# A change to a kernel

A Trainium2 kernel in raw Bass. Each change is traced through the code before it is run; then its result is given, and at the end why.

## The inputs

From the reference program:

~~~python
D_MODEL = 2048
BATCH = 1
SEQ = 256
DEPTH = 1
EPS = 1e-6
HEAD_DIM = 128
GLA_HEADS = 4
GLA_DK = 64
GLA_DV = 128
GLA_GATE_RANK = 16
GLA_TAU = 16.0
GLA_CHUNK = 64
DIL_HEADS = 12
DIL_PATTERNS = ((128, 1), (512, 4), (2048, 16))
ROPE_THETA = 500000.0
ROPE_DIM = HEAD_DIM // 4
MASK_VALUE = -1e30
PEER_HEADS = 8
PEER_NKEYS = 128
PEER_NEXPERTS = PEER_NKEYS * PEER_NKEYS
PEER_QDIM = 256
PEER_TOPK = 16
PEER_TOKEN_BLOCK = 128
GLA_QK_W = GLA_HEADS * GLA_DK
GLA_V_W = GLA_HEADS * GLA_DV
DIL_W = DIL_HEADS * HEAD_DIM
MIX_W = GLA_V_W + DIL_W
IN_SPLITS = (GLA_QK_W, GLA_QK_W, GLA_V_W, GLA_GATE_RANK, GLA_GATE_RANK, GLA_V_W, DIL_W, DIL_W, DIL_W)
IN_W = sum(IN_SPLITS)
MEM_LEN = 256
MIX_W_2 = D_MODEL
LRU_W = MIX_W_2 // 4
LRU_BLOCKS = 4
LRU_CONV = 4
LRU_C = 8.0
ML_W = 3 * MIX_W_2 // 8
ML_HEADS = 4
ML_DH = ML_W // ML_HEADS
ML_QKV_BLOCK = 4
ML_CONV = 4
ML_CHUNK = 128
MO_W = MIX_W_2 - LRU_W - ML_W
MO_HEADS = 6
MO_DH = MO_W // MO_HEADS
MOBA_BLOCK = 256
XA_DH = 128
def setup_inputs(seed=0):
    out = dict(first_inputs(seed))
    for name, value in second_inputs(seed + 1).items():
        if name != "x":
            out[name + "_2"] = value
    return out
def setup_inputs(seed=0):
    import zlib
    import numpy as np
    out = dict(_drawn_inputs(seed))
    spreads = {}
    factors = {'gla_bias_f': 2.737,
     'gla_out_g': 3.418,
     'q_norm_g': 5.546,
     'k_norm_g': 5.154,
     'mix_norm_g_2': 2.759,
     'lru_conv_b_2': 2.798,
     'lru_ba_2': 23.104,
     'lru_bx_2': 8.0,
     'ml_conv_b_2': 5.744,
     'ml_bi_2': 64.0,
     'ml_norm_g_2': 8.0,
     'xa_norm_g_2': 8.0,
     'mem_norm_g_2': 8.0,
     'final_norm_g_2': 7.48}
    for name, (base, spread) in spreads.items():
        noise = np.random.default_rng([zlib.crc32(name.encode()), seed]).standard_normal(out[name].shape)
        drawn = base * np.exp(spread * noise) if base else spread * noise
        out[name] = jnp.asarray(drawn.astype(out[name].dtype))
    for name, factor in factors.items():
        out[name] = (out[name] * factor).astype(out[name].dtype)
    return out
~~~

## The kernel

This version passes the check below. Parts that the changes do not touch are left out, as marked.

~~~python
import math
from contextlib import ExitStack
import numpy as np
import concourse.bass as bass
from concourse import mybir
F32 = mybir.dt.float32
F32R = mybir.dt.float32r
U32 = mybir.dt.uint32
I32 = mybir.dt.int32
ALU = mybir.AluOpType
ACT = mybir.ActivationFunctionType
AX = mybir.AxisListType
P = 128
D = 2048
T = 256
NT = T // P
KC = D // P
EPS = 1e-6
LN_EPS = 1e-5
NEG = -1e30
GLA_H, GLA_DK, GLA_DV, GLA_RANK, GLA_CHUNK, GLA_TAU = 4, 64, 128, 16, 64, 16.0
DIL_H, HD = 12, 128
ROPE = 32
HALF = ROPE // 2
PATTERNS = ((128, 1), (512, 4), (2048, 16))
PEER_H, PEER_K, PEER_TOP = 8, 128, 16
LRU_W, ML_W, MO_W = 512, 768, 768
# ... lines 28 to 50 left out
    count = sum(((np.abs(q // d - k // d) <= w // (2 * d)) & (q % d == k % d)).astype(int) for w, d in PATTERNS)
# ... lines 52 to 65 left out
    return np.ascontiguousarray(b.reshape(MO_H, NT, P, T).transpose(2, 0, 1, 3), dtype=np.float32).reshape(P, -1)
def pack(parts):
    at, n = {}, 0
    for name, a in parts.items():
        at[name] = (n, a.shape[1])
        n += a.shape[1]
    return np.ascontiguousarray(np.concatenate(list(parts.values()), axis=1)), at
def shaped(ap, *dims):
    if len(dims) == 1:
        return ap
    names = "abcd"[:len(dims)]
    return ap.rearrange(f"p ({' '.join(names)}) -> p {' '.join(names)}", **dict(zip(names, dims)))
GATE_M = 72
FIRST_CONSTS = P + 5 * KC
class Area:
    def __init__(self, *aps):
        self.aps = list(aps)
        self.used = [0] * len(aps)
    def take(self, *dims, parts=P):
        n = int(np.prod(dims))
        for i, ap in enumerate(self.aps):
            if self.used[i] + n <= ap.shape[1]:
                at = self.used[i]
                self.used[i] += n
                return shaped(ap[0:parts, at:at + n], *dims)
        raise ValueError(f"no room for {dims}")
class Chain:
    def __init__(self, eng, sem, count=0):
        self.eng, self.sem, self.count = eng, sem, count
# ... lines 95 to 98 left out
class Program:
    def __init__(self, nc, ctx, ins, out, where):
        self.nc, self.ctx, self.ins, self.out, self.where = nc, ctx, ins, out, where
        self.chunks = self.used = self.groups = 0
# ... lines 103 to 110 left out
        self.act_r = self.rounded("act_r", KC * T)
        self.mix_t = self.sb("mix_t", KC * T)
        self.mix_r = self.rounded("mix_r", KC * T)
# ... lines 114 to 118 left out
        self.sums = self.sb("sums", NT * 4 + 2)
        self.work = self.sb("work", 6144)
        self.work_r = self.rounded("work_r", 6144)
        self.banks = [ctx.enter_context(nc.psum_tensor(f"bank{i}", [P, 512], F32)) for i in range(8)]
        self.x3 = shaped(self.x[:, :], NT, D)
        self.act3 = shaped(self.act_t[:, :], KC, T)
# ... lines 125 to 130 left out
        self.squared, self.square_count = self.lasting_sem("squared"), 0
# ... lines 132 to 138 left out
    def sb(self, name, n):
        return self.ctx.enter_context(self.nc.sbuf_tensor(name, [P, n], F32))
    def rounded(self, name, n):
        return self.nc.alloc_sbuf_tensor_at(name, [P, n], F32R, offset=self.nc.sbuf_base - 4 * n)
    def lasting_sem(self, name):
        return self.ctx.enter_context(self.nc.semaphore(name))
    def sem(self, name):
        self.stage_sems.append(self.nc.alloc_semaphore(name=name))
        return self.stage_sems[-1]
# ... lines 148 to 152 left out
            def _(pool):
                for a in starts:
                    b = a
                    while b in nums:
                        b += 1
                    pool.sem_clear(range(a, b))
# ... lines 159 to 162 left out
        at = NT * 4
        act.activation(self.sums[:, at:at + 1], self.c("ones")[:, 0:1], ACT.Sqrt)
    def load_exp(self, act):
        at = NT * 4 + 1
        act.activation(self.sums[:, at:at + 1], self.c("ones")[:, 0:1], ACT.Exp)
    def c(self, name, *dims):
        at, n = self.where[name]
        return shaped(self.const[:, at:at + n], *(dims or (n,)))
DEEP = 2
SLOTS = 16 // DEEP
PER_TICK = 4 // DEEP
AHEAD = 3
class Job:
    def __init__(self, w, kind, dest, act, m=P, keep=None, add=False, deep=None):
        self.w, self.kind, self.dest, self.act, self.m, self.add = w, kind, dest, act, m, add
        self.keep = keep or m
        self.blocks, _, _, self.cols = w.shape
        self.groups = self.cols // m if kind == "feat" else NT
        self.deep = deep or DEEP
        self.chunks = KC // self.deep
        self.add_waits = ()
        self.taken_beside = self.squared_beside = False
        self.scale = None
        if kind == "fold":
            self.blocks, self.chunks = 4, 4 // self.deep
# ... lines 188 to 191 left out
class Chunk:
    def __init__(self, job, b, s):
        self.job, self.b, self.s = job, b, s
        self.opening, self.completing = s == 0, s == job.chunks - 1
        self.needs = []
class Stream:
    def __init__(self, k, order, banks=range(8), late_banks=None):
        self.k, self.chunks, self.taken, self.started = k, [], {}, 0
        open_blocks, turn = {}, 0
# ... lines 201 to 226 left out
    def at(self, job, b, s=0):
        return next(p for p, c in enumerate(self.chunks) if c.job is job and c.b == b and c.s == s)
    def load(self, sp, p):
        c = self.chunks[p]
        if c.load_wait is not None:
            sp.wait_ge(*c.load_wait)
        src = c.job.w[0] if c.job.kind == "fold" else c.job.w[c.b]
        deep = c.job.deep
        at = deep * (c.b * c.job.chunks + c.s if c.job.kind == "fold" else c.s)
# ... lines 236 to 243 stand in the diff
        self.load, self.scalar, self.vector, self.tensor, self.pool = [], [], [], [], []
    def runner(self, eng, programs):
# ... lines 246 to 255 left out
def project(k, stream, name, splits=(), upcoming=None, beside=None, junk=None):
    nc = k.nc
    beside = beside or Beside()
    chunks = stream.chunks
    act_high, act_low = k.sem(name + "_act_high"), k.sem(name + "_act_low")
    plain = lambda ap: ap.bitcast(F32)
    def high(c):
        return k.pieces_r[:, SLOTS + c.slot, 0:c.job.deep * c.job.cols]
    def low(c):
# ... lines 265 to 272 left out
    def split_high(act, n):
        src, hi, lo = splits[n]
        act.activation(hi, src, ACT.Copy).then_inc(act_high, 1)
    def split_low(dve, n):
        src, hi, lo = splits[n]
# ... lines 278 to 300 left out
    with nc.Block() as block:
        @block.sync
        def _(sp):
            at, rest = beside.runner(sp, beside.load)
            for p in range(len(chunks)):
                at_tick(at, p - AHEAD * PER_TICK)
                if p >= stream.started:
                    stream.load(sp, p)
            rest(len(chunks) // PER_TICK - AHEAD)
            if upcoming is not None:
                upcoming.start(sp)
        if beside.pool:
            @block.gpsimd
            def _(pool):
                at, rest = beside.runner(pool, beside.pool)
                rest(0)
# ... lines 317 to 357 left out
        def _(pe):
            at, rest = beside.runner(pe, beside.tensor)
            for p, c in enumerate(chunks):
# ... lines 361 to 367 left out
                for q in range(job.deep):
                    if q % 4 == 0 and q // 4 < len(parts_at(p)):
                        pe.wait_ge(act_low, parts_at(p)[q // 4] + 1)
                    for g, i in enumerate(c.banks):
                        if c.opening and q == 0 and c.bank_waits[g] is not None:
# ... lines 373 to 383 left out
                        if q == job.deep - 1 and c.completing:
                            m.then_inc(k.group_done, 1)
# ... lines 386 to 448 stand in the diff
        self.h3 = shaped(h[:, 0:NT * H_W], NT, H_W)
        self.gd_t = h[0:32, NT * H_W:NT * H_W + T]
        area = Area(h[:, NT * H_W + T:])
# ... lines 452 to 456 left out
        self.ms1, self.sd1, self.rstd1 = (area.take(NT) for _ in range(3))
        area = Area(x[:, :])
# ... lines 459 to 462 left out
        area = Area(w[:, :])
        self.keep = area.take(2, NT, GLA_H, P)
# ... lines 465 to 467 left out
        self.turned = shaped(w[:, 0:2048], 2 * DIL_G, T)
# ... lines 469 to 471 left out
        self.mix_r, self.act_r = shaped(k.mix_r[:, :], KC, T), shaped(k.act_r[:, :], KC, T)
        area = Area(w[:, 5120:5632])
        self.ms, self.sd = area.take(NT), area.take(NT)
# ... lines 475 to 480 left out
def norm1_beside(k, mem, beside, stream, name="norm1"):
    B, gain, ins = k.banks, k.c("norm1_g"), k.ins
    x_hi, x_lo = shaped(k.mix_r[:, :], KC, T), shaped(k.act_r[:, :], KC, T)
    junk = shaped(k.h[:, 0:NT * D], NT, 4, 512)
    ident_in, const_in, x_turned, x_high, x_low, squared_act, squared_dve, own, meaned, rooted, inverted = (
# ... lines 486 to 493 left out
    def load(sp):
        yield -AHEAD
        sp.dma_start(k.const[:, 0:FIRST_CONSTS], ins["consts"][:, 0:FIRST_CONSTS]).then_inc(ident_in, 16)
        for b in range(4):
            if b == 2:
                yield TICKS[b]
            sp.dma_start(k.x3[:, :, cols(b)], x_rows[:, :, cols(b)]).then_inc(x_in[b], 16)
        yield -AHEAD + 4
        sp.dma_start(k.const[:, FIRST_CONSTS:], ins["consts"][:, FIRST_CONSTS:]).then_inc(const_in, 16)
# ... lines 503 to 558 left out
        stream.chunks[n].needs = [(x_low, KC // 2 * (n + 1))]
    return const_in
def gla_beside(k, mem, beside, const_in, gates_in, qk_in, v_in, r_in, name="gla"):
    ins, B = k.ins, dict(zip(range(4, 8), k.banks[4:8]))
    h3, gd_t, up, bias, out_g = mem.h3, mem.gd_t, mem.up, mem.bias, mem.out_g
    la, tmp, grow, k_end, keep, q_t, k_t = mem.la, mem.tmp, mem.grow, mem.k_end, mem.keep, mem.q_t, mem.k_t
    state, decay, stats = mem.state, mem.decay, mem.stats
    q_in, k_in, y = grow, la, tmp
    S = lambda n: k.sem(f"{name}_{n}")
    arrived, cleared, summed = S("arrived"), S("cleared"), S("summed")
    logits, sized, exped, logged = (S(n) for n in ("logits", "sized", "exped", "logged"))
    la_ready, sums, tails, tails_out, exp_done, dec_done, q_done, k_done, ke_done = (S(n) for n in (
        "la_ready", "sums", "tails", "tails_out", "exp_done", "dec_done", "q_done", "k_done", "ke_done"))
    q_turned, q_out, k_turned, k_out, scores, kept, incs, states, o_done, o_sq, o_ms, o_sd, y_done, silu_done, y_turned, y_high, y_low = (
        S(n) for n in ("q_turned", "q_out", "k_turned", "k_out", "scores", "kept", "incs", "states", "o_done",
                       "o_sq", "o_ms", "o_sd", "y_done", "silu_done", "y_turned", "y_high", "y_low"))
# ... lines 575 to 581 left out
    def load(sp):
        yield 0
        sp.dma_start(up, ins["gla_up"]).then_inc(arrived, 16)
        sp.dma_start(bias, ins["gla_rows"][:, 0:512]).then_inc(arrived, 16)
        sp.dma_start(out_g, ins["gla_rows"][:, 512:1024]).then_inc(arrived, 16)
# ... lines 587 to 615 left out
        for bank, src, turned in ((4, q_in, q_turned), (6, k_in, k_turned)):
# ... lines 617 to 808 left out
DIL_G = 4
# ... lines 810 to 813 left out
def rotate_beside(k, mem, beside, blocks_in, name="rotate"):
    h3, gains, ss, sd, rs, rot = mem.h3, mem.gains, mem.qk_ss, mem.qk_sd, mem.qk_rs, mem.rot
    arrived, squared, meaned, rooted, rotated = (k.sem(f"{name}_{n}") for n in ("arrived", "squared", "meaned", "rooted", "rotated"))
    cos, sin = k.c("cos", NT, HALF), k.c("sin", NT, HALF)
    at = lambda n: (H_QD, H_KD)[n % 2] + n // 2 * 512
    def load(sp):
        yield 0
        sp.dma_start(gains, shaped(k.ins["qk_gain"], 2, HD)).then_inc(arrived, 16)
    def scalar(act):
        for n, tick in enumerate(QK_TICKS):
            yield tick
            act.wait_ge(*blocks_in[n])
            for i in range(QK_HEADS):
                t, j = divmod(i, DIL_G)
                act.activation(mem.qk_junk[:, i, :], h3[:, t, at(n) + j * HD:at(n) + (j + 1) * HD], ACT.Square,
                               accum_out=ss[:, n, i:i + 1]).then_inc(squared, 1)
            act.wait_ge(meaned, n + 1)
            act.activation(sd[:, n, :], rs[:, n, :], ACT.Sqrt).then_inc(rooted, 1)
# ... lines 832 to 860 left out
def dilated_beside(k, mem, beside, rotated, v_in, gla_low, in_ended, name="dilated"):
# ... lines 862 to 864 left out
    S = lambda n: k.sem(f"{name}_{n}")
    qk_turned, qk_taken, scored, biased, topped, exped, inverted, divided, turned, taken, mixed, stored, high, low = (S(n) for n in (
        "qk_turned", "qk_taken", "scored", "biased", "topped", "exped", "inverted", "divided", "turned", "taken", "mixed",
        "stored", "high", "low"))
    flat = lambda ap: ap.rearrange("p a b -> p (a b)")
    at = lambda n: (H_QD, H_KD)[n % 2] + n // 2 * 512
    GROUPS = DIL_H // DIL_G
    LAST = DIL_H - DIL_G
# ... lines 873 to 1001 left out
def norm2_beside(k, mem, beside, stream, out1, rstd, name="norm2"):
    B, gain = k.banks, k.c("norm2_g")
    turned, taken_act, taken_dve, own, meaned, rooted, inverted = (k.sem(f"{name}_{n}") for n in (
        "turned", "taken_act", "taken_dve", "own", "meaned", "rooted", "inverted"))
# ... lines 1006 to 1020 left out
    def scalar(act):
        for b, tick in enumerate(TICKS):
            yield tick
            if b == 3:
                act.wait_ge(meaned, 1)
                act.activation(mem.sd, mem.ms, ACT.Sqrt).then_inc(rooted, 1)
            act.wait_ge(turned, 2 * b + 1)
            for kc in (4 * b, 4 * b + 1):
                act.activation(k.act3[:, kc, :], turn_at(kc), ACT.Copy, scale=gain[:, kc:kc + 1]).then_inc(taken_act, 1)
# ... lines 1030 to 1045 left out
def first_block(k, from_act, residual, rstd):
    ins = k.ins
    mem = FirstMemory(k)
    gates = Job(ins["w_in_gates"], "feat", lambda b, g: mem.gd_t, from_act, m=GATE_M, keep=32, deep=KC // 2)
# ... lines 1050 to 1053 left out
        at = slice(n * s, n * s + n)
        return (mem.gla_hi[:, at, :], mem.gla_lo[:, at, :]) if at.start < GLA_H else (mem.out_hi(at), mem.out_lo(at))
    gla.scale = dil.scale = mem.rstd1
    out1 = Job(ins["w_out"], "tok", residual, mixed, add=True)
    order = [c for job in (gates, gla, dil) for c in job.in_order()] + out1.in_pairs()
    stream = Stream(k, order, banks=range(4), late_banks={(id(out1), 2): (4, 5), (id(out1), 3): (6, 7)})
    beside = Beside()
    const_in = norm1_beside(k, mem, beside, stream)
    gla_turned, gla_low = gla_beside(k, mem, beside, const_in, stream.out(gates, 0), *(stream.out(gla, b) for b in range(3)))
    squared, rotated = rotate_beside(k, mem, beside, [stream.out(dil, 3 * g + c) for g in range(DIL_H // DIL_G) for c in range(2)])
    last = stream.chunks[stream.at(dil, dil.blocks - 1, dil.chunks - 1)]
    low, stored = dilated_beside(k, mem, beside, rotated, [stream.out(dil, 3 * g + 2) for g in range(DIL_H // DIL_G)], gla_low,
                         (k.group_done, last.before + NT))
    x_back = k.sem("x_back")
    query_in = [k.sem(f"query_in{i}") for i in range(3)]
    keys_in, gain_in = k.sem("keys_in"), k.sem("gain_in")
    def load(sp):
# ... lines 1071 to 1085 left out
        stream.chunks[stream.at(out1, 0, s)].needs = [need]
# ... lines 1087 to 1098 left out
def query_piece(k, room, kc):
    half = KC // 2
    if room < 2:
        at = k.h[:, room * 4096 + kc // half * 2048:room * 4096 + kc // half * 2048 + 2048]
    else:
        at = k.h[:, 10240:12288] if kc >= half else k.mem_kv[:, :]
    return shaped(at, half, 2 * PEER_K)
def load_query(sp, k, head, loaded):
    w = k.ins["w_query"][head] if head < PEER_H else k.ins["xa_wkv"][head - PEER_H]
    room, _ = query_room(head)
# ... lines 1109 to 1115 stand in the diff
    query_there = lambda head: (query_in[query_room(head)[0]], 32 * query_room(head)[1])
    keys = shaped(k.h[:, 8192:10240], 2 * PEER_H, PEER_K)
    gain = k.h[:, 10240:12288]
    q_t = shaped(k.h[:, 12288:13312], 2, 2, T)
    xn = shaped(k.mix_t[:, :], NT, D)
# ... lines 1121 to 1125 left out
    mem = shaped(k.h[:, 8192:12288], NT, D)
    act_rows = shaped(k.act_t[:, :], NT, D)
    area = Area(k.work[:, :])
# ... lines 1129 to 1133 left out
    diag = area.take(2, P)
    coef = area.take(2, K)
    gates = area.take(2, K)
# ... lines 1137 to 1147 left out
    low, total, inv = area.take(2, 1), area.take(2, 1), area.take(2, 1)
    dots = area.take(2, K)
    gelu = area.take(2, K)
    S = lambda n: k.sem(f"{name}_{n}")
    query_done, query_out, scored, stored, staged_done = S("query_done"), S("query_out"), S("scored"), S("stored"), S("staged")
    first_query, first_out, first_scored, first_staged = (S(n) for n in ("first_query", "first_out", "first_scored", "first_staged"))
    selected, gated, gates_ready, own, act_own = (S(n) for n in ("selected", "gated", "gates_ready", "own", "act_own"))
    dotted, added, diag_ready, acc_out, gained = (S(n) for n in ("dotted", "added", "diag_ready", "acc_out", "gained"))
# ... lines 1156 to 1161 stand in the diff
            sp.wait_ge(gained, NT)
            load_query(sp, k, 2, query_in)
            for head in range(3, PEER_H):
                sp.wait_ge(query_done, query_before(head) + 1)
                load_query(sp, k, head, query_in)
            sp.wait_ge(scored, PEER_H)
            sp.dma_start(mem, ins["mem"].rearrange("(t p) d -> p t d", p=P)).then_inc(mem_in, 16)
# ... lines 1169 to 1174 stand in the diff
                bank = B[4 + p]
                if parts[0] == 0:
                    pe.wait_ge(*query_there(head))
                    if of_memory:
                        pe.wait_ge(query_out, head - 1)
                        pe.wait_ge(mem_out, TURNS)
# ... lines 1181 to 1230 left out
            pe.wait_ge(keys_in, 16)
            first_score(0)
            first_tokens(1, 0, B[5][:, 0:P], range(6, KC)).then_inc(first_query, 1)
# ... lines 1234 to 1244 left out
            for n in range(UNITS):
                for j in range(K):
                    if n < PEER_H - 2:
                        query(n + 2, n % 2, [j])
                    if n == PEER_H + 1 and j % 2 == 0:
# ... lines 1250 to 1255 stand in the diff
        @block.scalar
        def _(act):
            flat = lambda a: a.rearrange("p a b -> p (a b)")
            step = Chain(act, act_own)
            def take_query(head, p):
                act.wait_ge(query_done, head + 1)
                act.activation(flat(q_t[:, p, :, :]), B[4 + p][:, :], ACT.Copy).then_inc(query_out, 1)
            def stage(n, p):
                if n >= 2:
                    act.wait_ge(selected, n - 1)
                if n < PEER_H:
                    act.wait_ge(scored, n + 1)
                    act.activation(flat(staged[:, p, :, :]), B[6 + p][:, 0:256], ACT.Copy, scale=rstd[:, 0:1]).then_inc(staged_done, 1)
                    act.activation(later[:, n, :], B[6 + p][:, 256:512], ACT.Copy, scale=rstd[:, 1:2]).then_inc(stored, 1)
# ... lines 1270 to 1272 left out
                act.activation(flat(staged[:, p, :, :]), later[:, n - PEER_H, :], ACT.Copy).then_inc(staged_done, 1)
# ... lines 1274 to 1297 left out
            for c in range(2):
                act.wait_ge(first_scored, c + 1)
                act.activation(staged[:, 0, c, :], B[6 + c][:, 0:PEER_K], ACT.Copy, scale=rstd[:, 0:1]).then_inc(staged_done if c else first_staged, 1)
            act.wait_ge(query_done, 1)
            act.activation(q_t[:, 0, :, P:2 * P], shaped(B[0][:, 0:2 * P], 2, P), ACT.Copy).then_inc(query_out, 1)
            act.wait_ge(scored, 1)
            act.activation(later[:, 0, :], B[1][:, 0:2 * PEER_K], ACT.Copy, scale=rstd[:, 1:2]).then_inc(stored, 1)
            take_query(1, 1)
            gate(0, 0)
            for n in range(UNITS):
# ... lines 1308 to 1310 left out
                for j in range(K):
                    weigh(n, j)
                    if n == PEER_H - 1 and j == 4:
                        act.wait_ge(mem_in, 16)
                        for t in range(NT):
                            act.activation(act_rows[:, t, :], mem[:, t, :], ACT.Square, accum_out=mem_ms[:, t:t + 1]).then_inc(mem_squared, 1)
                    if n == PEER_H and j == 4:
                        act.wait_ge(mem_meaned, 1)
# ... lines 1319 to 1324 stand in the diff
                        for e in range(2):
                            kc = 2 * g + e
                            m = act.activation(k.act3[:, kc, :], B[4 + g % 4][:, e * T:(e + 1) * T], ACT.Copy,
                                               scale=k.c("mem_g")[:, kc:kc + 1])
                        m.then_inc(mem_out, 1)
# ... lines 1330 to 1335 left out
        def _(pool):
            for n in range(UNITS):
                pool.wait_ge(selected, n + 1)
                for j in range(K):
                    d = n * K + j
                    if d >= DEPTH:
                        pool.wait_ge(added, d - DEPTH + 1)
                    pool.nop(nofuse=True)
                    pool.indirect_dma_start(slots[:, d % DEPTH, :, :].rearrange("p a b -> p (a b)"), None, ins["peer_rows"],
                                            bass.IndirectOffsetOnAxis(ap=rows[:, n % 2, j:j + 1], axis=0)) \
                        .then_inc(row_in[d % DEPTH], 16)
        @block.vector
        def _(dve):
# ... lines 1349 to 1398 left out
            def take_sums(t):
                dve.wait_ge(added, (t + 1) * PEER_H * K)
                for c in range(4):
                    dst = k.x3[:, t, c * 512:(c + 1) * 512]
                    dve.tensor_tensor(dst, B[c][:, :], dst, ALU.add).then_inc(acc_out, 1)
# ... lines 1404 to 1406 left out
            for n in range(UNITS):
                p, t = n % 2, n // PEER_H
                pieces = select(n + 1, 1 - p) if n + 1 < UNITS else iter(())
                for j in range(K):
# ... lines 1411 to 1416 left out
                    if n == PEER_H - 1 and j == 12:
                        dve.wait_ge(mem_squared, NT)
                        dve.tensor_scalar(mem_rstd, mem_ms, 1.0 / D, EPS, ALU.mult, ALU.add).then_inc(mem_meaned, 1)
                    if n == PEER_H and j == 12:
                        dve.wait_ge(mem_rooted, 1)
                        dve.reciprocal(mem_ms, mem_sd).then_inc(mem_own, 1)
# ... lines 1423 to 1433 stand in the diff
def conv(dve, step, out, x, w, b, chunks, done):
    for c in chunks:
# ... lines 1436 to 1445 left out
class SecondMemory:
    def __init__(self, k):
# ... lines 1448 to 1451 left out
        area = Area(x[:, :])
        self.xc, self.gate_i, self.a, self.th = (area.take(CH, T) for _ in range(4))
        area = Area(w[:, :])
# ... lines 1455 to 1465 left out
        self.gates_t = area.take(T, parts=8)
# ... lines 1467 to 1482 left out
        self.oz = shaped(h[:, S_ML_OZ:S_ML_OZ + NT * 2 * ML_W], NT, 2 * ML_W)
# ... lines 1484 to 1508 left out
    def load(sp):
        yield 0
        sp.dma_start(par, ins["lru_cols"]).then_inc(arrived, 16)
        sp.dma_start(wa, ins["lru_wa"]).then_inc(arrived, 16)
        sp.dma_start(wx, ins["lru_wx"]).then_inc(arrived, 16)
# ... lines 1514 to 1553 left out
    def tensor(pe):
        yield 9
        pe.wait_ge(conv_done, 2)
        pe.wait_ge(arrived, 48)
        pe.wait_ge(sums_out, 1)
        for c in range(CH):
            for g, w in enumerate((wa, wx)):
                m = pe.matmul(B[c][:, g * T:(g + 1) * T], w[:, c, :], xc[:, c, :], start=True, stop=True)
            m.then_inc(gates_in, 1)
# ... lines 1563 to 1620 left out
    def load(sp):
        yield 0
        sp.dma_start(mem.ml_cols, ins["ml_cols"]).then_inc(arrived, 16)
        sp.dma_start(blk_w, ins["ml_qkv"]).then_inc(arrived, 16)
        sp.dma_start(bias, ins["ml_rows"][:, 0:8]).then_inc(arrived, 16)
        yield 18
        sp.wait_ge(lru_gates_out, 8)
        sp.dma_start(norm_g, ins["ml_rows"][:, 8:8 + ML_W]).then_inc(norm_in, 16)
# ... lines 1629 to 1988 left out
    def scalar(act):
        yield 47
        act.wait_ge(lru_done, 1)
        act.wait_ge(num_free, 3)
        act.activation(mem.lru_hi, mem.lru_z, ACT.Copy).then_inc(high, 1)
    def vector(dve):
        yield 47
        dve.wait_ge(high, 1)
        dve.tensor_tensor(mem.lru_lo, mem.lru_z, mem.lru_hi.bitcast(F32), ALU.subtract).then_inc(low, 1)
# ... lines 1998 to 2011 left out
    def load(sp):
        for h in range(MO_H):
            yield 44 + h
            sp.wait_ge(ml_done, NT)
            sp.dma_start(flat(alibi[:, h, :, :]), ins["alibi"][:, h * NT * T:(h + 1) * NT * T]).then_inc(arrived, 16)
# ... lines 2017 to 2115 left out
def residual_beside(k, beside, away, ml_done, back):
    def load(sp):
        for i in range(8):
            yield 50 + i
            sp.wait_ge(ml_done, NT)
            at = slice(i * 512, (i + 1) * 512)
            sp.dma_start(k.x[:, at], away[:, at]).then_inc(back, 16)
    beside.load.append(load)
def last_norm(k, gain, arrived, name="final"):
# ... lines 2125 to 2127 left out
    ms, sd, inv = area.take(NT), area.take(NT), area.take(NT)
    meaned, rooted, own, done, stored = (k.sem(f"{name}_{n}") for n in ("meaned", "rooted", "own", "done", "stored"))
    parts = [(t, slice(e * D // 2, (e + 1) * D // 2)) for t in range(NT) for e in range(2)]
    with nc.Block() as block:
        @block.sync
        def _(sp):
            for n, (t, cols) in enumerate(parts):
                sp.wait_ge(done, n + 1)
                sp.dma_start(k.out[t * P:(t + 1) * P, cols], y[:, t, cols]).then_inc(stored, 16)
            sp.wait_ge(stored, 16 * len(parts))
        @block.scalar
        def _(act):
            act.wait_ge(meaned, 1)
            act.activation(sd, inv, ACT.Sqrt).then_inc(rooted, 1)
        @block.vector
        def _(dve):
            dve.wait_ge(k.squared, k.square_count)
            dve.tensor_reduce(ms, k.sums3, AX.X, ALU.add).then_inc(own, 1)
            dve.wait_ge(own, 1)
            dve.tensor_scalar(inv, ms, 1.0 / D, EPS, ALU.mult, ALU.add).then_inc(meaned, 1)
            dve.wait_ge(rooted, 1)
            dve.reciprocal(inv, sd).then_inc(own, 1)
            dve.wait_ge(own, 2)
            dve.wait_ge(arrived, 16)
            for t, cols in parts:
                dve.scalar_tensor_tensor(y[:, t, cols], k.x3[:, t, cols], inv[:, t:t + 1], gain[:, cols], ALU.mult, ALU.mult).then_inc(done, 1)
def build(nc, ins, out, where):
    with ExitStack() as ctx:
        k = Program(nc, ctx, ins, out, where)
# ... lines 2157 to 2169 stand in the diff
        area = Area(k.h[:, S_SPARE + 64:S_ML_U])
        self.ms, self.sd, self.scale = (area.take(NT) for _ in range(3))
        self.top, self.den = area.take(XA_H, NT), area.take(2, XA_H, NT)
        self.q = shaped(k.h[:, 0:XA_H * T], XA_H, T)
        self.s_sb, self.p_sb, self.pt_sb = mem.mo_s, mem.mo_p, mem.mo_pt
        self.junk = shaped(k.h[:, S_MO_Q + MO_H * T:S_MO_Q + MO_H * T + NT * D], NT, 4, 512)
        self.hi = shaped(k.h_r[:, S_MO_V:S_MO_V + XA_H * T], XA_H, T)
        self.lo = shaped(k.h_r[:, S_MO_V - XA_H * T - 1024:S_MO_V - 1024], XA_H, T)
        self.gain = k.work[:, 512:512 + D]
def memory_beside(k, room, beside, stream, out2, mem_q, mem_out, name="xa"):
# ... lines 2180 to 2183 left out
    gain = k.c("xa_g")
    s_sb, p_sb, pt_sb, top, den = room.s_sb, room.p_sb, room.pt_sb, room.top, room.den
    S = lambda n: k.sem(f"{name}_{n}")
    x_turned, x_high, x_low, squared, summed, meaned, rooted, inverted, scale_done = (S(n) for n in (
        "x_turned", "x_high", "x_low", "squared", "summed", "meaned", "rooted", "inverted", "scale_done"))
    scored, biased, topped, exped, inv_done, divided, turned, taken, mixed, high, low, gain_in = (S(n) for n in (
# ... lines 2190 to 2196 left out
    def load(sp):
        yield at(4)
        last = stream.chunks[stream.at(out2, 3, out2.chunks - 1)]
        sp.wait_ge(k.group_done, last.before + NT)
        sp.dma_start(room.gain, k.ins["final_row"]).then_inc(gain_in, 16)
# ... lines 2202 to 2217 left out
        def turn(h):
            pe.wait_ge(divided, 2 * h + 2)
            if h >= 1:
                pe.wait_ge(taken, h)
            for t in range(NT):
                for s in range(NT):
                    m = pe.transpose(B[6][:, s * T + t * P:s * T + (t + 1) * P], p_sb[:, h % 2, t, s * P:(s + 1) * P], k.c("ident"))
            m.then_inc(turned, 1)
# ... lines 2226 to 2274 left out
        def take(h):
            act.wait_ge(turned, h + 1)
            if h >= 2:
                act.wait_ge(mixed, h - 1)
            act.activation(flat(pt_sb[:, h % 2, :, :]), B[6][:, :], ACT.Copy).then_inc(taken, 1)
# ... lines 2280 to 2380 left out
    beside.load.append(load)
    beside.tensor.append(tensor)
    beside.scalar.append(scalar)
    beside.vector.append(vector)
# ... lines 2385 to 2400 stand in the diff
            return mem.lru_hi[:, at, :], mem.lru_lo[:, at, :]
        at = slice(at.start - 4, at.stop - 4)
        return mem.rest_hi[:, at, :], mem.rest_lo[:, at, :]
    out2 = Job(ins["w_out_2"], "tok", residual, mixed, add=True)
    out2.squared_beside = True
    room = MemoryRoom(k, mem)
    mem_q = Job(ins["xa_wq"], "feat", lambda b, g: room.q[:, b, :], from_act, deep=KC // 2)
    mem_q.taken_beside = True
    mem_out = Job(ins["xa_wo"], "fold", residual, lambda s, n: (room.hi[:, n * s:n * s + n, :], room.lo[:, n * s:n * s + n, :]), add=True)
    order = [c for job in (gates, lru, ml_u, ml_oz, mo_v, mo) for c in job.in_order()] + out2.in_pairs()
    order += [(mem_q, h, s) for h, s in ((0, 0), (1, 0), (0, 1), (1, 1), (2, 0), (2, 1), (3, 0), (3, 1))]
# ... lines 2412 to 2422 stand in the diff
                                             stream.out(ml_oz, 2), lru_gates_out, a_done)
    lru_low = lru_split_beside(k, mem, beside, lru_done, num_free)
    mo_low = moba_beside(k, mem, beside, *([stream.out(mo, 3 * n + i) for n in range(2)] for i in range(3)), stream.out(mo_v, 1),
                         ml_done, ml_low)
    residual_beside(k, beside, away, ml_done, back)
    for e in range(2):
        for s, needs in enumerate(([(lru_low, 1)], [(ml_low, 2)], [(ml_low, 3), (mo_low, 1)], [(mo_low, 2)])):
# ... lines 2430 to 2436 stand in the diff
def blocks_of(w, cols):
    kk, n = w.shape
# ... lines 2439 to 2445 left out
def lay_out(i):
# ... lines 2447 to 2471 left out
    half = MO_W // 2
    mo = [cut(n) for n in (7, 8, 10)]
# ... lines 2474 to 2498 left out
def kernel(**inputs):
# ... lines 2500 to 2503 left out
    ins = {name: nc.dram_tensor(f"in_{name}_dram", a.shape, mybir.dt.from_np(a.dtype), kind="ExternalInput").ap()
# ... lines 2505 to 2509 left out
~~~

## The check

Each version is built for the chip and then run in the instruction-level simulator with its race detector on. The run must end, and the outputs must be finite and agree with the reference within bounds. A version can fail by a data race, a semaphore race, a deadlock, NaN or inf, wrong values, a read of memory that it has not written, or a refusal by the build. The simulator fills memory that was never written with NaN and refuses most reads of bytes that still belong to an earlier tile.

## Change 1, to the kernel above

~~~diff
--- before.py
+++ after.py
@@ -236,8 +236,8 @@
         dst = shaped(self.k.pieces[:, c.slot, 0:deep * c.job.cols], deep, c.job.cols)
         sp.dma_start(dst, src[:, at:at + deep, :]).then_inc(self.k.loaded[c.slot], 16)
         self.started = p + 1
-    def start(self, sp):
-        for p in range(min(SLOTS, len(self.chunks))):
+    def start(self, sp, count=SLOTS):
+        for p in range(min(count, len(self.chunks))):
             self.load(sp, p)
 class Beside:
     def __init__(self):
@@ -386,63 +386,71 @@
                         elif q == job.deep - 1 and g == job.groups - 1:
                             m.then_inc(k.slot_used, 1)
             rest(len(chunks) // PER_TICK)
-def normalise(k, name, src3, gain, dst3, upcoming=None, late=None):
-    nc = k.nc
-    xs = shaped(k.mix_t[:, :], NT, D)
-    area = Area(k.work[:, :])
-    ms, sd, rstd = area.take(NT), area.take(NT), area.take(NT)
-    squared, meaned, rooted = k.sem(name + "_squared"), k.sem(name + "_meaned"), k.sem(name + "_rooted")
-    inverted, scaled, turned = k.sem(name + "_inverted"), k.sem(name + "_scaled"), k.sem(name + "_turned")
-    own_squared, scaled_act = k.sem(name + "_own_squared"), k.sem(name + "_scaled_act")
-    out_act, out_dve = k.sem(name + "_out_act"), k.sem(name + "_out_dve")
-    half = lambda e: slice(e * D // 2, (e + 1) * D // 2)
-    with nc.Block() as block:
-        @block.sync
-        def _(sp):
-            if upcoming is not None:
-                upcoming.start(sp)
-            if late is not None:
-                late(sp)
-        @block.scalar
-        def _(act):
-            act.activation(xs[:, 0, :], src3[:, 0, :], ACT.Square, accum_out=ms[:, 0:1]).then_inc(squared, 1)
-            act.wait_ge(meaned, 1)
-            act.activation(sd[:, :], rstd[:, :], ACT.Sqrt).then_inc(rooted, 1)
-            act.wait_ge(inverted, 1)
-            for e in range(2):
-                act.activation(xs[:, 0, half(e)], src3[:, 0, half(e)], ACT.Copy, scale=ms[:, 0:1]).then_inc(scaled_act, 1)
-            for kc in range(0, KC, 2):
-                act.wait_ge(turned, kc + 1)
-                act.activation(dst3[:, kc, :], k.banks[kc % 8][:, 0:T], ACT.Copy, scale=gain[:, kc:kc + 1]) \
-                   .then_inc(out_act, 1)
-        @block.vector
-        def _(dve):
-            dve.tensor_tensor_reduce(xs[:, 1, :], src3[:, 1, :], src3[:, 1, :], 1.0, 0.0, ALU.mult, ALU.add, ms[:, 1:2]) \
-               .then_inc(own_squared, 1)
-            dve.wait_ge(squared, 1)
-            dve.wait_ge(own_squared, 1)
-            dve.tensor_scalar(rstd[:, :], ms[:, :], 1.0 / D, EPS, ALU.mult, ALU.add).then_inc(meaned, 1)
-            dve.wait_ge(rooted, 1)
-            dve.reciprocal(ms[:, :], sd[:, :]).then_inc(inverted, 1)
-            dve.wait_ge(inverted, 1)
-            for e in range(2):
-                dve.tensor_scalar(xs[:, 1, half(e)], src3[:, 1, half(e)], ms[:, 1:2], None, ALU.mult).then_inc(scaled, 1)
-            for kc in range(1, KC, 2):
-                dve.wait_ge(turned, kc + 1)
-                dve.tensor_scalar(dst3[:, kc, :], k.banks[kc % 8][:, 0:T], gain[:, kc:kc + 1], None, ALU.mult) \
-                   .then_inc(out_dve, 1)
-        @block.tensor
-        def _(pe):
-            for kc in range(KC):
-                if kc % (KC // 2) == 0:
-                    pe.wait_ge(scaled_act, kc // (KC // 2) + 1)
-                    pe.wait_ge(scaled, kc // (KC // 2) + 1)
-                if kc >= 8:
-                    pe.wait_ge(out_dve if kc % 2 else out_act, (kc - 8) // 2 + 1)
-                for t in range(NT):
-                    ins = pe.transpose(k.banks[kc % 8][:, t * P:(t + 1) * P], xs[:, t, kc * P:(kc + 1) * P],
-                                       k.c("ident"))
-                ins.then_inc(turned, 1)
+class MixNorm:
+    def __init__(self, k):
+        col = lambda i: k.sums[:, i:i + 1]
+        self.sum0, self.mean0, self.sd0, self.rstd0, self.half_a, self.half_b, self.sum1, self.mean1 = (col(i) for i in range(8))
+        self.sd1, self.rstd1 = self.half_a, self.half_b
+        self.diag = [k.h[:, 12800 + t * P:12800 + (t + 1) * P] for t in range(NT)]
+        self.hi, self.lo = shaped(k.act_r[:, :], KC, T), shaped(k.mix_r[:, :], KC, T)
+        self.junk = shaped(k.h[:, S_ML_OZ:S_ML_OZ + 2048], 2, 1024)
+        self.gain, self.banks = k.c("mix_g"), k.banks[4:8]
+    def turned_at(self, kc):
+        return self.banks[kc // 4][:, kc % 4 * P:(kc % 4 + 1) * P]
+    def turn(self, k, pe, t, g):
+        for kc in range(4 * g, 4 * g + 4):
+            m = pe.matmul(self.turned_at(kc), k.x3[:, t, kc * P:(kc + 1) * P], self.diag[t], start=True, stop=True)
+        return m
+    def take_high(self, act, t, kc):
+        return act.activation(self.hi[:, kc, t * P:(t + 1) * P], self.turned_at(kc), ACT.Copy, scale=self.gain[:, kc:kc + 1])
+    def take_low(self, dve, t, kc):
+        at = slice(t * P, (t + 1) * P)
+        return dve.scalar_tensor_tensor(self.lo[:, kc, at], self.turned_at(kc), self.gain[:, kc:kc + 1],
+                                        self.hi[:, kc, at].bitcast(F32), ALU.mult, ALU.subtract)
+def mix_norm_beside(k, norm, beside, stream, away, spilled, name="norm_mix"):
+    half_squared, meaned, rooted, inverted, diag_ready, turned, high, low, own = (k.sem(f"{name}_{n}") for n in (
+        "half_squared", "meaned", "rooted", "inverted", "diag_ready", "turned", "high", "low", "own"))
+    half = lambda e: k.x3[:, 1, e * 1024:(e + 1) * 1024]
+    def load(sp):
+        yield 0
+        sp.wait_ge(turned, 4)
+        sp.dma_start(away, k.x[:, :]).then_inc(spilled, 16)
+    def scalar(act):
+        yield -AHEAD
+        act.activation(norm.junk[:, 0, :], half(0), ACT.Square, accum_out=norm.half_a).then_inc(half_squared, 1)
+        act.wait_ge(meaned, 1)
+        act.activation(norm.sd1, norm.mean1, ACT.Sqrt).then_inc(rooted, 1)
+        yield -AHEAD + 1
+        for kc in range(KC):
+            act.wait_ge(turned, kc // 4 + 1)
+            norm.take_high(act, 1, kc).then_inc(high, 1)
+    def vector(dve):
+        yield -AHEAD
+        dve.tensor_tensor_reduce(norm.junk[:, 1, :], half(1), half(1), 1.0, 0.0, ALU.mult, ALU.add, norm.half_b).then_inc(own, 1)
+        dve.wait_ge(own, 1)
+        dve.wait_ge(half_squared, 1)
+        dve.tensor_tensor(norm.sum1, norm.half_a, norm.half_b, ALU.add).then_inc(own, 1)
+        dve.wait_ge(own, 2)
+        dve.tensor_scalar(norm.mean1, norm.sum1, 1.0 / D, EPS, ALU.mult, ALU.add).then_inc(meaned, 1)
+        dve.wait_ge(rooted, 1)
+        dve.reciprocal(norm.rstd1, norm.sd1).then_inc(inverted, 1)
+        dve.wait_ge(inverted, 1)
+        dve.tensor_scalar(norm.diag[1], k.c("ident"), norm.rstd1, None, ALU.mult).then_inc(diag_ready, 1)
+        yield -AHEAD + 1
+        for kc in range(KC):
+            dve.wait_ge(high, kc // 4 * 4 + 4)
+            norm.take_low(dve, 1, kc).then_inc(low, 1)
+    def tensor(pe):
+        yield 0
+        pe.wait_ge(diag_ready, 1)
+        for g in range(4):
+            norm.turn(k, pe, 1, g).then_inc(turned, 1)
+    beside.load.append(load)
+    beside.tensor.append(tensor)
+    beside.scalar.append(scalar)
+    beside.vector.append(vector)
+    for n in range(2):
+        stream.chunks[n].needs = [(low, KC // 2 * (n + 1))]
 class FirstMemory:
     def __init__(self, k):
         h, x, w = k.h, k.x, k.work
@@ -1109,7 +1117,7 @@
     half = KC // 2
     for kc in (0, half):
         sp.dma_start(query_piece(k, room, kc), w[:, kc:kc + half, :]).then_inc(loaded[room], 16)
-def peer(k, query_in, keys_in, gain_in, rstd, name="peer"):
+def peer(k, query_in, keys_in, gain_in, rstd, norm, upcoming, name="peer"):
     nc, ins, B = k.nc, k.ins, k.banks
     UNITS, K, DEPTH = NT * PEER_H, PEER_TOP, 4
     wq = lambda head, kc: query_piece(k, query_room(head)[0], kc)[:, kc % (KC // 2), :]
@@ -1156,6 +1164,9 @@
     mem_in, mem_squared, mem_meaned, mem_rooted, mem_own, mem_scaled, mem_turned, mem_out = (S(n) for n in (
         "mem_in", "mem_squared", "mem_meaned", "mem_rooted", "mem_own", "mem_scaled", "mem_turned", "mem_out"))
     row_in = [S(f"row_in{i}") for i in range(DEPTH)]
+    norm_squared, norm_meaned, norm_rooted, norm_inverted, norm_diag, norm_turned, norm_high, norm_low = (S(n) for n in (
+        "norm_squared", "norm_meaned", "norm_rooted", "norm_inverted", "norm_diag", "norm_turned", "norm_high", "norm_low"))
+    LAST, NORM_AT = UNITS - 1, (8, 10, 12, 14)
     with nc.Block() as block:
         @block.sync
         def _(sp):
@@ -1169,6 +1180,10 @@
             for head in range(KV0, KV1):
                 sp.wait_ge(query_done, query_before(head) + 1)
                 load_query(sp, k, head, query_in)
+            for i in range(DEPTH):
+                sp.wait_ge(row_in[i], 16 * (UNITS * K // DEPTH))
+            sp.wait_ge(added, UNITS * K - 2)
+            upcoming.start(sp, SLOTS // 2)
         @block.tensor
         def _(pe):
             def query(head, p, parts, of_memory=False):
@@ -1250,6 +1265,9 @@
                         turn_memory(j // 2)
                     if 0 <= n - PEER_H - 2 < KV1 - KV0:
                         query(n - 2, n % 2, [j], of_memory=True)
+                    if n == LAST and j in NORM_AT:
+                        pe.wait_ge(norm_diag, 1)
+                        norm.turn(k, pe, 0, NORM_AT.index(j)).then_inc(norm_turned, 1)
                     add_row(n, j)
                 if n < PEER_H - 2:
                     score(n + 2, n % 2)
@@ -1319,6 +1337,20 @@
                         act.activation(mem_sd, mem_rstd, ACT.Sqrt).then_inc(mem_rooted, 1)
                     if j == GATE_AT and n + 1 < UNITS:
                         gate(n + 1, 1 - p)
+                    if n == LAST and j == 1:
+                        act.wait_ge(acc_out, 4)
+                        act.activation(act_rows[:, 0, :], k.x3[:, 0, :], ACT.Square, accum_out=norm.sum0).then_inc(norm_squared, 1)
+                    if n == LAST and j == 3:
+                        act.wait_ge(norm_meaned, 1)
+                        act.activation(norm.sd0, norm.mean0, ACT.Sqrt).then_inc(norm_rooted, 1)
+                    if n == LAST and j == 6:
+                        act.wait_ge(norm_inverted, 1)
+                        act.activation(norm.diag[0], k.c("ident"), ACT.Copy, scale=norm.rstd0).then_inc(norm_diag, 1)
+                    if n == LAST and j - 1 in NORM_AT:
+                        g = NORM_AT.index(j - 1)
+                        act.wait_ge(norm_turned, g + 1)
+                        for kc in range(4 * g, 4 * g + 4):
+                            norm.take_high(act, 0, kc).then_inc(norm_high, 1)
                     if n == PEER_H + 1 and j % 2 == 1:
                         g = j // 2
                         act.wait_ge(mem_turned, g + 1)
@@ -1423,11 +1455,25 @@
                         dve.wait_ge(mem_own, 1)
                         for m in range(NT):
                             dve.tensor_scalar(mem[:, m, :], mem[:, m, :], mem_ms[:, m:m + 1], None, ALU.mult).then_inc(mem_scaled, 1)
+                    if n == LAST and j == 3:
+                        dve.wait_ge(norm_squared, 1)
+                        dve.tensor_scalar(norm.mean0, norm.sum0, 1.0 / D, EPS, ALU.mult, ALU.add).then_inc(norm_meaned, 1)
+                    if n == LAST and j == 6:
+                        dve.wait_ge(norm_rooted, 1)
+                        dve.reciprocal(norm.rstd0, norm.sd0).then_inc(norm_inverted, 1)
+                    if n == LAST and j in (12, 14):
+                        for kc in range(2 * j - 24, 2 * j - 20):
+                            dve.wait_ge(norm_high, kc // 4 * 4 + 4)
+                            norm.take_low(dve, 0, kc).then_inc(norm_low, 1)
                     d = n * K + j
                     row = slots[:, d % DEPTH, 0, :]
                     dve.wait_ge(row_in[d % DEPTH], 16 * (d // DEPTH + 1))
                     dve.tensor_tensor_reduce(row, row, xn[:, t, :], 1.0, 0.0, ALU.mult, ALU.add, dots[:, p, j:j + 1]) \
                        .then_inc(dotted, 1)
+            dve.wait_ge(dotted, UNITS * K)
+            for kc in range(KC // 2, KC):
+                dve.wait_ge(norm_high, kc // 4 * 4 + 4)
+                norm.take_low(dve, 0, kc).then_inc(norm_low, 1)
             take_sums(1)
 S_LRU_Z, S_LRU_X, S_SPARE, S_ML_U, S_MO_Q, S_MO_K, S_MO_Z, S_ML_OZ, S_MO_V = 0, 1024, 2048, 2560, 4096, 5632, 7168, 8704, 11776
 LOG1P_TERMS = 8
@@ -2157,13 +2203,14 @@
         act_lo = shaped(k.act_r[:, :], KC, T)
         mix_hi = shaped(k.mix_r[:, :], KC, T)
         from_act = lambda s, n=4: (mix_hi[:, n * s:n * s + n, :], act_lo[:, n * s:n * s + n, :])
-        split_act = [(k.act3[:, 4 * s:4 * s + 4, :], *from_act(s, 4)) for s in range(4)]
         residual = lambda b, g: k.x3[:, g, b * 512:(b + 1) * 512]
         rstd = k.work[:, 6142:6144]
         query_in, keys_in, gain_in = first_block(k, from_act, residual, rstd)
-        peer(k, query_in, keys_in, gain_in, rstd)
+        norm = MixNorm(k)
+        jobs, stream = second_stream(k, norm, from_act, residual)
+        peer(k, query_in, keys_in, gain_in, rstd, norm, stream)
         k.recycle()
-        gain, gain_in = second_block(k, split_act, from_act, residual)
+        gain, gain_in = second_block(k, norm, jobs, stream)
         last_norm(k, gain, gain_in)
 class MemoryRoom:
     def __init__(self, k, mem):
@@ -2385,16 +2432,17 @@
     for n, need in ((0, (x_low, KC // 2)), (2, (x_low, KC)), (8, (low, 2)), (11, (low, 4))):
         stream.chunks[first + n].needs = [need]
     return gain_in
-def second_block(k, split_act, from_act, residual):
+def second_stream(k, norm, from_act, residual):
     ins = k.ins
     mem = SecondMemory(k)
+    from_mix = lambda s, n=4: (norm.hi[:, n * s:n * s + n, :], norm.lo[:, n * s:n * s + n, :])
     feat = lambda at: lambda b, g: k.h[:, at(b) + g * T:at(b) + (g + 1) * T]
-    gates = Job(ins["w_in_ml_gates"], "feat", lambda b, g: mem.gates_t, from_act, m=GATE_M, keep=8, deep=KC // 2)
-    lru = Job(ins["w_in_lru"], "feat", feat(lambda b: (S_LRU_X, S_LRU_Z)[b]), from_act)
-    ml_u = Job(ins["w_in_ml_u"], "feat", feat(lambda b: S_ML_U + b * 3 * T), from_act)
-    ml_oz = Job(ins["w_in_ml_oz"], "tok", lambda b, g: mem.oz[:, g, b * 512:(b + 1) * 512], from_act)
-    mo_v = Job(ins["w_in_mo_v"], "tok", lambda b, g: mem.mo_v[:, g, b * 384:(b + 1) * 384], from_act)
-    mo = Job(ins["w_in_mo"], "feat", feat(lambda b: (S_MO_Q, S_MO_K, S_MO_Z)[b % 3] + b // 3 * 3 * T), from_act)
+    gates = Job(ins["w_in_ml_gates"], "feat", lambda b, g: mem.gates_t, from_mix, m=GATE_M, keep=8, deep=KC // 2)
+    lru = Job(ins["w_in_lru"], "feat", feat(lambda b: (S_LRU_X, S_LRU_Z)[b]), from_mix)
+    ml_u = Job(ins["w_in_ml_u"], "feat", feat(lambda b: S_ML_U + b * 3 * T), from_mix)
+    ml_oz = Job(ins["w_in_ml_oz"], "tok", lambda b, g: mem.oz[:, g, b * 512:(b + 1) * 512], from_mix)
+    mo_v = Job(ins["w_in_mo_v"], "tok", lambda b, g: mem.mo_v[:, g, b * 384:(b + 1) * 384], from_mix)
+    mo = Job(ins["w_in_mo"], "feat", feat(lambda b: (S_MO_Q, S_MO_K, S_MO_Z)[b % 3] + b // 3 * 3 * T), from_mix)
     def mixed(s, n):
         at = slice(n * s, n * s + n)
         if at.start < 4:
@@ -2412,11 +2460,13 @@
     order += [(mem_out, b, 0) for b in range(3)] + [(mem_out, b, 1) for b in range(3)] + [(mem_out, 3, s) for s in range(2)]
     stream = Stream(k, order, banks=range(4), late_banks={(id(out2), 2): (4, 5), (id(out2), 3): (6, 7),
                                                           (id(mem_out), 2): (4, 5), (id(mem_out), 3): (6, 7)})
+    return (mem, room, gates, lru, ml_u, ml_oz, mo_v, mo, out2, mem_q, mem_out), stream
+def second_block(k, norm, jobs, stream):
+    mem, room, gates, lru, ml_u, ml_oz, mo_v, mo, out2, mem_q, mem_out = jobs
     away = k.nc.dram_tensor("residual_away", [P, NT * D], F32).ap()
     beside = Beside()
     spilled, back = k.sem("residual_spilled"), k.sem("residual_back")
-    normalise(k, "norm_mix", k.x3, k.c("mix_g"), k.act3, upcoming=stream,
-              late=lambda sp: sp.dma_start(away, k.x[:, :]).then_inc(spilled, 16))
+    mix_norm_beside(k, norm, beside, stream, away, spilled)
     a_done = k.sem("ml_a_done")
     lru_gates_out, lru_done = lru_beside(k, mem, beside, stream.out(lru, 0), stream.out(lru, 1), spilled, a_done)
     ml_done, num_free, ml_low = mlstm_beside(k, mem, beside, stream.out(gates, 0), [stream.out(ml_u, b) for b in range(2)],
@@ -2430,7 +2480,7 @@
             stream.chunks[stream.at(out2, e, s * PER_TICK)].needs = needs
     out2.add_waits = [(back, 16 * 8)]
     gain_in = memory_beside(k, room, beside, stream, out2, mem_q, mem_out)
-    project(k, stream, "in2", split_act, beside=beside, junk=room.junk)
+    project(k, stream, "in2", beside=beside, junk=room.junk)
     return room.gain, gain_in
 def padded(w, n):
     return np.pad(w, ((0, 0), (0, n - w.shape[1])))
~~~

### Trace

1. Hunks in order.
- `Stream.start`: gains `count`, default SLOTS = 8.
- `normalise` is removed. `MixNorm` adds columns 0..7 of `k.sums`, two diagonals at `k.h` 12800:13056, hi = `act_r`, lo = `mix_r`, junk at `k.h` 8704:10752, banks 4..7. `mix_norm_beside` adds nine semaphores and handles token tile 1.
- `peer`: eight semaphores, four chunk loads at the end of sync, tile 0 norm in unit 15 on PE, ACT and DVE, plus a DVE tail.
- `build`: the stream is made before `peer`; `split_act` goes.
- `second_stream` / `second_block` split; the input jobs read `from_mix`; `project` has no splits.

2. Loads in `peer`. `upcoming.start(sp, SLOTS // 2)` loads chunks 0..3. If the rows fill `pieces` (their definition is left out), row slot 0 covers pieces 0..3 and row slot 1 covers 4..7. Can a row be alive there? The sync queue waits for each `row_in[i]` at 16 * 64 = 1024, so all gathers have landed, and `added` at 254, so rows d = 0..253 are consumed. Rows 254 and 255 use slots 2 and 3. `added` also follows the dot product of the same row, through the weighting. Closed on that layout.

3. The remainder in `project`: `if p >= stream.started`. After the early start, `started` is 4. Trips p = 0..3 skip; p = 4 loads and sets 5; p = 5 follows, and so on. Nothing is loaded twice. `loaded` belongs to the program and is already shared by stages; its declaration is left out. If it were a stage semaphore, `k.recycle()` would clear it, but `lasting_sem` exists for such names. Constructing the stream earlier takes counters from `k`, and no printed line of `peer` changes them.

4. Bytes of hi and lo in unit 15. lo for kc covers `mix_t` columns kc*256 to kc*256+127. `xn` is the same tensor: tile 0 is 0:2048, tile 1 is 2048:4096. Does an early lo write damage `xn[:, 1, :]`, still read by the dots? j = 12 gives kc 0..3, j = 14 gives kc 4..7, ending at column 1919, all within tile 0, whose last dots were in unit 7. kc 8..15 come after `dve.wait_ge(dotted, UNITS * K)`, which is 256. Closed.

5. hi goes to `act_t` bytes. The memory features there are read by queries for `n - PEER_H - 2` from 0; with four kv pieces (inferred from XA width) the last is unit 13. ACT next writes `act_rows[:, 0, :]` in unit 15, j = 1. The takers of the last kv result are in omitted lines. The Square junk and later hi writes are ordered through `norm_squared`, DVE's `norm_meaned`, and so on to `norm_inverted`, on which ACT waits.

6. Diagonal 0 at 12800:12928 lies in `q_t[:, 1]`, 12800:13312. The last query scores precede unit 8; kv queries end at 13. No printed line uses it in unit 15.

7. Deadlock in unit 15, by hand. ACT j = 1, after its weigh, waits `acc_out` 4, raised by `take_sums(0)` for 128 additions, then squares. DVE j = 3 waits `norm_squared`: ACT needs only dots 0 and 1 for it. ACT j = 3 waits `norm_meaned`, issued before DVE's dot 3. DVE j = 6 waits `norm_rooted`: ACT needs dot 3, issued. ACT j = 6 waits `norm_inverted`, then gives `norm_diag`. PE j = 8 waits it before row 8; ACT to j = 6 needs no later row. ACT j = 9 waits `norm_turned` 1, issued before PE's row 8. DVE j = 12 waits `norm_high` 4 from ACT j = 9; j = 14 waits 8 from ACT j = 11. The tail waits 12 and 16, from ACT j = 13 and 15, with all dots issued. No cycle.

8. PSUM. `turned_at(kc)` is bank 4 + kc//4, columns kc%4*128; group g fills one bank. Four `start=True` matmuls share it; the Trainium skill's PSUM page says the flag clears bits, not data, so nothing is lost as none accumulates. ACT reads bank 4 + g after the group's increment, which rests on matmuls completing in order. DVE waits `kc // 4 * 4 + 4`, so ACT has left that bank. Rows accumulate in banks 0..3, separate. Does PE overwrite an unread kv result? ACT's `norm_diag` follows its earlier takes, if ACT makes them.

9. Arithmetic. matmul(x[token, feature], diag) gives x transposed times rstd per token; ACT multiplies by gain and rounds; DVE computes product minus hi. `scalar_tensor_tensor` has one PSUM tensor and one SBUF tensor, a legal mix. `from_mix` returns (act_r, mix_r), matching hi and lo. Tile 0 columns 0:128 and tile 1 columns 128:256 cover T.

10. Columns. `sd1` replaces `half_a` and `rstd1` replaces `half_b`. Both were read by the sum, which raised `own` to 2 before `meaned`. The last column is 7; table loads use 8 and 9. `sums3` of the first stage is already consumed by the second norm.

11. Second stage order. ACT and DVE meet on `half_squared`, `meaned`, `rooted`; DVE gives `diag_ready`. PE tick 0 needs only this, turns four groups, and chunk 0 then waits `low` 8, chunk 1 `low` 16. ACT at tick -2 waits `turned`, which PE gives before chunk 0. Sync reaches tick 0 at p = 6 and waits `turned` 4; chunks 0..5 are already issued, and PE's turn needs no load. No cycle.

12. Spill. `away` is copied after `turned` 4, so tile 1 is no longer read by the norm when `spilled` lets the LRU part write `x`; tile 0 was read in `peer`. The square over halves is behind `diag_ready`. Tick-0 parameter loads have hidden destinations, but they had no spill wait before either, and now they come behind `turned` 4.

13. Junk 8704:10752 overlaps `oz`, and diagonal 1 at 12928:13056 overlaps `mo_v`. Both are written by later groups, whose `group_done` follows chunk 1, itself behind `low` 16 and PE's turns. Banks 4..7 are reused only after chunk 1 too, for PE work at tick 1 or later.

14. Semaphores: eight more in the first two stages, nine against eleven removed in the last; the visible names stay under the 256 on the core, of which some are reserved. `in2` waits on no split, as its `needs` replace them.

15. Weighing: no printed line yields a fault. The riskiest new access is the lo write over `xn` while dots run, closed by the kc < 8 range and by `dve.wait_ge(dotted, UNITS * K)`; next is the early load, closed by `added` at 254. What remains lies in omitted lines: kv takes, `pieces` layout, recycled names. The forecast is a pass.

Verdict before the run: it passes the check (chance of passing: 82 in 100).

### Result

The version passed the check. It also gave the right result on a Trainium2 chip.

## Why change 1 passed

A near version failed with a data race:

~~~text
PsumBankConflict: PSUM bank conflict (core 0): DVE READ(bank4) and the earlier Activation READ(bank4) both use PSUM bank 4, partitions 0-31, and nothing orders them: the earlier instruction is Activation instruction #1158 and engine DVE is only synchronized with Activation instructions through #1155.
Prior Instruction I-7628 : ACT Activation out=[dt.float32r@act_r_50_set+768:[[4096, 128], [1, 128]]] in=[dt.float32@bank4_set+384:[[512, 128], [1, 128]], 0, dt.float32@const_set+163:[[3010, 128], [1, 1]], 0] func=ActivationFunctionType.Copy  update:S[peer_norm_high]++1
[cut]
~~~

From that version to this one:

~~~diff
--- before.py
+++ after.py
@@ -392,5 +392,5 @@
         self.sum0, self.mean0, self.sd0, self.rstd0, self.half_a, self.half_b, self.sum1, self.mean1 = (col(i) for i in range(8))
         self.sd1, self.rstd1 = self.half_a, self.half_b
-        self.diag = [k.h[:, 12288 + t * P:12288 + (t + 1) * P] for t in range(NT)]
+        self.diag = [k.h[:, 12800 + t * P:12800 + (t + 1) * P] for t in range(NT)]
         self.hi, self.lo = shaped(k.act_r[:, :], KC, T), shaped(k.mix_r[:, :], KC, T)
         self.junk = shaped(k.h[:, S_ML_OZ:S_ML_OZ + 2048], 2, 1024)
@@ -439,5 +439,5 @@
         yield -AHEAD + 1
         for kc in range(KC):
-            dve.wait_ge(high, kc + 1)
+            dve.wait_ge(high, kc // 4 * 4 + 4)
             norm.take_low(dve, 1, kc).then_inc(low, 1)
     def tensor(pe):
@@ -1464,5 +1464,5 @@
                     if n == LAST and j in (12, 14):
                         for kc in range(2 * j - 24, 2 * j - 20):
-                            dve.wait_ge(norm_high, kc + 1)
+                            dve.wait_ge(norm_high, kc // 4 * 4 + 4)
                             norm.take_low(dve, 0, kc).then_inc(norm_low, 1)
                     d = n * K + j
@@ -1473,5 +1473,5 @@
             dve.wait_ge(dotted, UNITS * K)
             for kc in range(KC // 2, KC):
-                dve.wait_ge(norm_high, kc + 1)
+                dve.wait_ge(norm_high, kc // 4 * 4 + 4)
                 norm.take_low(dve, 0, kc).then_inc(norm_low, 1)
             take_sums(1)
~~~

In unit 15 and at the start of the second stage, ACT and DVE both read banks 4 to 7. ACT writes hi from `turned_at(kc)`; DVE re-reads the same bank for lo. `self.banks[kc // 4]` puts four kc values in one bank, so a per-kc wait is not enough.

The line that keeps it right is `dve.wait_ge(norm_high, kc // 4 * 4 + 4)`, with the same form on `high` for tile 1. DVE enters a bank only after ACT's fourth read of it.

The near version waited `kc + 1`. Its message names an ACT Copy from `bank4_set+384` to `act_r_50_set+768`, updating `peer_norm_high`: that is kc = 3 of tile 0. DVE was synchronized only through #1155 while #1158 was still open. Three instructions apart fits kc = 0 against kc = 3, so the DVE read is likely the one for kc = 0, in the `j in (12, 14)` loop. The other two waits had the same fault in form; no run names them. The repair also moved `self.diag` from 12288 to 12800 in `k.h`; the message does not concern that line, and no run shown tests it apart.

The PSUM skill page gives the rule, and the message applies it: two engines on one bank and quadrant collide, read against read included. PE is kept off by filling a whole bank before `norm_turned` rises and by moving to the next bank for the next group.

The trace in hindsight. Step 8 decided it: "DVE waits `kc // 4 * 4 + 4`, so ACT has left that bank" is exactly what the near version lacked. Step 15 ranked the lo write over `xn` and the early load higher; both are ordered as steps 4 and 2 say.

Step 14 is false in "nine against eleven removed": `normalise` made ten semaphores. The conclusion stands.

Step 2 rested on a guessed `pieces` layout, step 3 on the hidden declaration of `loaded`, steps 5 and 8 on hidden takes of the kv results, and step 13 on the hidden shape of `mo_v`. The pass finds no fault at these places in the simulator, and the chip run gave the right result; neither shows the hidden lines themselves.

To carry over. When two engines read PSUM results that are packed several to a bank, check that the second engine's wait counts the first engine's last access to the whole bank, not to the single slice.
